# A change to a kernel

A Trainium2 kernel in raw Bass. Each change is traced through the code before it is run; then its result is given, and at the end why.

## The inputs

From the reference program:

~~~python
D_MODEL = 1024
BATCH = 1
SEQ = 256
DEPTH = 1
D_MIX = 2 * D_MODEL
ATTN_WIDTH = D_MIX // 2
SB_HEAD_DIM = 64
SB_HEADS = ATTN_WIDTH // SB_HEAD_DIM
SB_BLOCK = 128
SSD_WIDTH = D_MIX - ATTN_WIDTH
SSD_HEAD_DIM = 64
SSD_HEADS = SSD_WIDTH // SSD_HEAD_DIM
SSD_GROUPS = 2
SSD_STATE = 128
SSD_CONV_K = 4
SSD_CHUNK = 128
SSD_CONV_CH = SSD_WIDTH + 2 * SSD_GROUPS * SSD_STATE
IN_SPLITS = (ATTN_WIDTH, ATTN_WIDTH, ATTN_WIDTH, SSD_WIDTH, SSD_WIDTH,
             SSD_GROUPS * SSD_STATE, SSD_GROUPS * SSD_STATE, SSD_HEADS)
D_IN = sum(IN_SPLITS)
MEM_LEN = 256
XA_HEADS = 4
XA_HEAD_DIM = D_MODEL // XA_HEADS
D_FF = 2816
EPS = 1e-6
ATTN_HEADS = 8
ATTN_KV_HEADS = 2
ATTN_GROUP = ATTN_HEADS // ATTN_KV_HEADS
ATTN_HEAD_DIM = 64
ATTN_WIDTH_2 = ATTN_HEADS * ATTN_HEAD_DIM
KV_WIDTH = ATTN_KV_HEADS * ATTN_HEAD_DIM
WINDOW = 128
ATTN_BLOCK = 128
HGRN_HEADS = 4
HGRN_DK = 128
HGRN_DV = 128
HGRN_WIDTH = HGRN_HEADS * HGRN_DK
HGRN_V_WIDTH = HGRN_HEADS * HGRN_DV
def setup_inputs(seed=0):
    out = dict(first_inputs(seed))
    for name, value in second_inputs(seed + 1).items():
        if name != "x":
            out[name + "_2"] = value
    return out
def setup_inputs(seed=0):
    import zlib
    import numpy as np
    out = dict(_drawn_inputs(seed))
    spreads = {}
    factors = {'ffn1_pre_g': 2.783,
     'ffn1_post_g': 3.715,
     'conv_b': 3.043,
     'ssd_norm_g': 3.923,
     'attn_norm_g': 4.078,
     'mix_post_g': 3.105,
     'xa_pre_g': 3.593,
     'xa_post_g': 3.559,
     'ffn2_pre_g': 4.792,
     'ffn2_post_g': 16.88,
     'norm_mix_g_2': 5.718,
     'attn_sinks_2': 109.515,
     'hgrn_lb_logits_2': 8.0,
     'hgrn_norm_g_2': 8.0,
     'norm_ffn_g_2': 31.904,
     'norm_final_g_2': 23.091}
    for name, (base, spread) in spreads.items():
        noise = np.random.default_rng([zlib.crc32(name.encode()), seed]).standard_normal(out[name].shape)
        drawn = base * np.exp(spread * noise) if base else spread * noise
        out[name] = __import__('jax').numpy.asarray(drawn.astype(out[name].dtype))
    for name, factor in factors.items():
        out[name] = (out[name] * factor).astype(out[name].dtype)
    return out
~~~

## The kernel

This version passes the check below. Parts that the changes do not touch are left out, as marked.

~~~python
import collections
import math
from contextlib import ExitStack
import concourse.bass as bass
from concourse import mybir
F32 = mybir.dt.float32
U32 = mybir.dt.uint32
I32 = mybir.dt.int32
F32R = mybir.dt.float32r
ALU = mybir.AluOpType
ACT = mybir.ActivationFunctionType
AX = mybir.AxisListType
P = 128
D = 1024
T = 256
EPS = 1e-6
NRAW = 4
# ... lines 18 to 29 left out
        self.engine, self.own, self.n, self.met, self.named = engine, own, 0, {}, {}
    def wait_ge(self, sem, value):
        if self.met.get(sem, 0) < value:
            self.met[sem] = value
            self.engine.wait_ge(sem, value)
    def mark(self, name=""):
        self.n += 1
        self.named.setdefault(name, []).append(self.n)
        return 1
    def nth(self, name, k):
        return self.named[name][k - 1] if k > 0 else 0
# ... lines 41 to 43 left out
def weight_plan(A):
    plan, first = [], {}
    def cols(name, w, a, n, kt=8):
        first.setdefault(name, len(plan))
        per = 2048 // kt
        for c in range(a, a + n, per):
            plan.append(w.rearrange("(c p) n -> p c n", p=P)[:, :, c:c + per])
    def rows(name, w, j0, n):
        first.setdefault(name, len(plan))
        for j in range(j0, j0 + n, 2):
            plan.append(w.rearrange("(j p) n -> p j n", p=P)[:, j:j + 2, :])
    def ffn(name, wgu, wd):
        for i in range(NFF):
            cols(name, wgu, i * 256, 256)
            cols(name, wgu, 2816 + i * 256, 256)
            if i:
# ... lines 60 to 66 stand in the diff
    cols("kv", kv, 0, 512)
    for i in range(4):
        rows("w_out", wo, 2 * i, 2)
        cols("kv", kv, 512 + 256 * i, 256)
    rows("w_out", wo, 8, 8)
    cols("kv", kv, 1536, 512)
    cols("wq", A["xa_wq"][0], 0, 1024)
# ... lines 74 to 84 stand in the diff
    cols("w_in_2", w2, 4608, 256)
    cols("proj", A["w_attn_proj_2"][0], 0, 1024, 4)
    cols("proj", A["w_hgrn_proj_2"][0], 0, 1024, 4)
    rows("w_out_2_rest", A["w_out_2"][0], 2, 6)
    cols("peer_q", A["w_peer_q_2"][0], 0, 2048)
    return plan, first
def body(nc, ctx, A, out):
    S = Signals(nc, ctx)
    pe, act, dve = Lane(nc.tensor, S["tensor"]), Lane(nc.scalar, S["scalar"]), Lane(nc.vector, S["vector"])
    pool, sp = Lane(nc.gpsimd, None), Lane(nc.sync, None)
    plan, first = weight_plan(A)
    def sb(name, shape, dt=F32):
        return ctx.enter_context(nc.sbuf_tensor(name, shape, dt))
    H = sb("H", [P, 2, D])
    XN = sb("XN", [P, 2, D])
    JA = sb("JA", [P, D])
    GB = sb("GB", [P, 2, D])
# ... lines 102 to 108 left out
    with ExitStack() as early:
        YY, XH, XL = [early.enter_context(nc.sbuf_tensor(n, [P, k, T], F32R)) for n, k in (("YY", 32), ("XH", 8), ("XL", 8))]
        WH, WL = [early.enter_context(nc.sbuf_tensor(n, [P, NCONV, 2048], F32R)) for n in ("WH", "WL")]
    GS = sb("GS", [P, 20, D])
    ps = ctx.enter_context(nc.psum_tensor("ps", [P, 8, 512], F32))
    bank = [ps[:, i, :] for i in range(8)]
    pair = [ps[:, 2 * i:2 * i + 2, :].rearrange("p a b -> p (a b)") for i in range(4)]
    xn_ps = (pair[3], pair[0])
    NT = (XH[:, :, :], XL[:, :, :])
    ident, ones, negtri, negones, tri_le, tri_gt, bt_le, bt_gt = [cst[:, i, :] for i in range(8)]
# ... lines 119 to 129 left out
    def two(v):
        return v.rearrange("p (a b) -> p a b", a=2)
# ... lines 132 to 144 left out
    def pg(name, c):
        return PG[:, col[name] + c:col[name] + c + 1]
    ROWS = ("ffn1_post_g", "mix_post_g", "xa_post_g", "ffn2_post_g", "norm_ffn_g_2", "norm_final_g_2")
    dtb, alog, dsk, sink = sm(16), sm(16), sm(16), sm(8)
    ssq, rs, msq, half_c, eps_c = sm(2), sm(2), sm(2), sm(16), sm(1)
# ... lines 150 to 159 left out
    qT, kT, Z = ar(0, 8, 256), ar(2048, 8, 256), ar(4096, 2, D)
# ... lines 161 to 164 left out
    xc, xn, bn = ar(6144, 12, 256), ar(9216, 2, D), ar(11264, 256)
    xraw = [ar(11520 + 259 * i, 259) for i in range(3)]
    V = Y = XN
# ... lines 168 to 186 left out
    aq, ak, av = ar(0, 4, 256), ar(1024, 256), ar(1280, 2, 128)
    hq, kn, lf, hv, hg = ar(1536, 4, 256), ar(2560, 2, 512), ar(3584, 2, 512), ar(4608, 2, 512), ar(5632, 4, 256)
# ... lines 189 to 215 left out
    spots += [a2(D), ar(3072, D), ar(4096, D), ar(5120, D), LB[:, :, :].rearrange("p a b -> p (a b)")]
    EARLY = len(spots)
    spots += [GS[:, i, :] for i in range(8, 20)]
    spots += [RAW[:, i // 2, D * (i % 2):D * (i % 2) + D] for i in range(8)]
    assert at[0] <= 14604
    NORM = {n: i for i, n in enumerate(("ffn1_pre", "ffn1_post", "mix_pre", "mem", "ssd", "ssd1", "mix_post", "xa_pre",
# ... lines 222 to 227 stand in the diff
    MEM = first["mem"]
    NSPLIT = len(plan) - 1
    def load_of(k):
        return k if k < MEM else k + 1
    WBUF = [(WH[:, i, :], WL[:, i, :]) for i in range(NCONV)]
    WBUF += [tuple(YY[:, a:a + 8, :].rearrange("p a b -> p (a b)") for a in (b, b + 8)) for b in (16, 0)]
# ... lines 234 to 241 left out
    at_bank = {}
# ... lines 243 to 248 left out
        SCHEDULE += [("items", range(j, t)), ("tile", (i, 0)), ("items", range(t, t + 2)), ("tile", (i, 1)),
                     ("items", range(t + 2, t + 4)), ("evict", i), ("items", range(t + 4, t + 5)), ("scores", i),
                     ("items", range(t + 5, t + 7)), ("keep", i)]
# ... lines 252 to 266 left out
        for table, row in (("U", j), ("V", j - LAG)):
# ... lines 268 to 284 left out
    def pe_program():
        freed = [(S["const"], 0)] * 8
# ... lines 287 to 293 left out
        ball, b47, b03, b45 = ring(*range(8)), ring(4, 5, 6, 7), ring(0, 1, 2, 3), ring(4, 5)
# ... lines 295 to 301 left out
        def mm3x(out_, w, x, start, stop):
            mm(out_, x[0], w[0], start, False)
            mm(out_, x[1], w[0], False, False)
            return mm(out_, x[0], w[1], False, stop)
        def wait_warm(b, n):
            pe.wait_ge(*freed[b])
            pe.wait_ge(S["const"], 13)
            for _ in range(n):
                mm(bank[b], ident, cst[:, 4:8, :].rearrange("p a b -> p (a b)"), True)
        def piece(kt, gone_by):
            k = taken[0]
            taken[0] += 1
            gone[k] = gone_by
            pe.wait_ge(S["lo"], k + 1)
            return operand(k, kt)
        def operand(k, kt):
            return [x.rearrange("p (k n) -> p k n", k=kt) for x in WBUF[buf_of[k]]]
        def wcols(w, c, a, n):
            return w[0][:, c, a:a + n], w[1][:, c, a:a + n]
        def xtok(x, c, half):
            return [v[:, c, half * 128:half * 128 + 128] for v in x]
        def tile2(i, w, nt, done, n):
            for r in range(2):
                for c in range(8):
                    pe.wait_ge(S["turned"], 4 * nt + c // 2 + 1)
                    ins = mm3(bank[i][:, r * 256:r * 256 + 256], wcols(w, c, r * 128, 128),
                              (XH[:, c, :], XL[:, c, :]), c == 0, c == 7)
            ins.then_inc(pe.own, pe.mark(done))
        def nat2(i, w, nt, done, n):
            for half in range(2):
                for c in range(8):
                    pe.wait_ge(S["turned"], 4 * nt + c // 2 + 1)
# ... lines 334 to 339 stand in the diff
                i = at_bank[done, n0 + j] = banks()
                pe.wait_ge(*freed[i])
                kind(i, w, nt, done, n0 + j)
                freed[i] = evicted(j)
                yield j
# ... lines 345 to 357 left out
        def turn(src, name, ready, n, banks):
            q = TURN[name]
            for pr in range(4):
                i = at_bank["turn", q, pr] = banks()
                pe.wait_ge(*freed[i])
                pe.wait_ge(S[ready], n)
                pe.wait_ge(S["const"], 6)
                for cc in range(2):
                    for half in range(2):
                        c = 2 * pr + cc
                        ins = nc.tensor.transpose(bank[i][:, cc * 256 + half * 128:cc * 256 + half * 128 + 128],
                                                  src[:, half, c * 128:(c + 1) * 128], ident)
                ins.then_inc(pe.own, pe.mark("tr"))
                freed[i] = (S["turned"], 4 * q + pr + 1)
        def ffn(name, nt):
# ... lines 373 to 376 left out
            for i in range(NFF):
                bb = [b47(), b47()]
                for q in range(2):
                    w = piece(8, ("gate_mm", NFF * f + i + 1) if q == 0 else ("gu", 22 * f + 2 * i + 2))
                    for r in range(2):
                        at_bank["gu", 22 * f + 2 * i + r] = bb[r]
                        pe.wait_ge(*freed[bb[r]])
                        for c in range(8):
                            pe.wait_ge(S["turned"], 4 * nt + c // 2 + 1)
# ... lines 386 to 396 left out
            for i in range(4):
                freed[i] = (S["post_g"], 2 * POST[name] + i // 2 + 1)
        pe.wait_ge(S["const"], 6)
        pe.wait_ge(S["gains"], 16 * 12)
        nc.tensor.transpose(bank[7][:, 0:n_rows1], AR[0:n_rows1, 0:128], ident[0:n_rows1, 0:n_rows1])
        nc.tensor.transpose(bank[7][:, 112:160], AR[0:48, 128:256], ident[0:48, 0:48]).then_inc(pe.own, pe.mark("gain_t"))
# ... lines 403 to 416 stand in the diff
            pe.wait_ge(S["const"], 13)
            if j == 0:
                pe.wait_ge(*freed[7])
            mm(bank[7][:, 0:256], ones, sqb, j == 0, j == 7).then_inc(pe.own, pe.mark("att_sum"))
            freed[7] = (S["rb_sqrt"], 1)
        def at_values(h):
            i, o = h % 2, 64 * (h % 2)
            pe.wait_ge(S["a_masked"], h + 1)
            pe.wait_ge(S["v_out"], 4)
# ... lines 426 to 428 left out
            mm(bank[6][o:o + 64, 128:256], V[:, 1, 64 * h:64 * h + 64], at_[i][:, 256:384], False).then_inc(pe.own, pe.mark("att_pv"))
# ... lines 430 to 438 left out
        def at_scores(h):
# ... lines 440 to 442 left out
            pe.wait_ge(S["q_out"], 4)
            pe.wait_ge(S["k_out"], 4)
# ... lines 445 to 461 left out
        for j in product(tile2, 6, nt, b45, "win", 16, lambda j: (S["x_out"], 2 * j + 2)):
# ... lines 463 to 470 left out
        freed[i] = (S["dt_in"], 1)
# ... lines 472 to 474 left out
        for half in range(2):
# ... lines 476 to 499 left out
        freed[i] = (S["xt_out"], 5)
# ... lines 501 to 505 left out
        freed[i] = (S["da"], 1)
# ... lines 507 to 513 left out
        freed[i] = (S["cb"], 1)
# ... lines 515 to 580 left out
        for jp in range(5, 8):
# ... lines 582 to 587 left out
        for _ in product(tile2, 4, TURN["xa"], b03, "xq_mm", 0, lambda j: (S["xq"], j + 1)):
            pass
        for half in range(2):
# ... lines 591 to 603 left out
        for half in range(2):
# ... lines 605 to 627 left out
            freed[i] = (S["o_lo"], h + 1)
        for jp in range(4):
            accumulate("wo", jp, 4, oT, 2 * jp, "o_lo", jp + 1)
        for i in range(4):
            freed[i] = (S["post_g"], 2 * POST["xa"] + i // 2 + 1)
        wait_warm(4, 7)
# ... lines 634 to 645 stand in the diff
        for half in range(2):
            for c in range(8):
                ins = mm3x(bank[i][:, 256 + half * 128:384 + half * 128], wcols(w, c, 128, 128), xtok(NT, c, half),
                           c == 0, c == 7)
        ins.then_inc(pe.own, pe.mark("win2"))
        freed[i] = (S["akv"], 1)
# ... lines 652 to 661 left out
        for h in range(8):
            o, j = 64 * (h // 4), h % 4
            i = at_bank["s", h] = ball()
            pe.wait_ge(*freed[i])
            pe.wait_ge(S["aq"], 2)
            pe.wait_ge(S["akv"], 1)
            mm(bank[i][:, 0:128], aq[o:o + 64, j, 0:128], ak[o:o + 64, 0:128], True)
            mm(bank[i][:, 128:384], aq[o:o + 64, j, 128:256], ak[o:o + 64, 0:256], False).then_inc(pe.own, pe.mark("s_mm"))
# ... lines 670 to 676 stand in the diff
        for _ in product(tile2, 2, nt, ball, "win2", 7, lambda j: (S["hq"], j + 1)):
            pass
        for _ in product(tile2, 2, nt, ball, "win2", 9, lambda j: (S["hg"], j + 1)):
            pass
        for h in range(8):
# ... lines 682 to 686 left out
            nc.tensor.transpose(bank[i][:, 256:384], S0[:, h, :], ident).then_inc(pe.own, pe.mark("p_t"))
            freed[i] = (S["pT2_a"] if h % 2 else S["pT2_d"], h // 2 + 1)
        for jp in range(2):
# ... lines 690 to 702 left out
        for jp in range(2):
# ... lines 704 to 723 left out
        for half in range(2):
# ... lines 725 to 744 left out
        for _ in product(tile2, 1, nt, b67, "win2", 11, lambda j: (S["ga"], 1)):
            pass
        for half in range(2):
# ... lines 748 to 763 left out
        for j in product(tile2, 3, nt, b67, "win2", 12, lambda j: (S["ga"], j + 2)):
            across(j + 1)
            additions(j + 1)
        for j in product(tile2, 4, nt, b67, "win2", 15, lambda j: (S["gh"], j + 1)):
# ... lines 768 to 772 left out
        for jp in range(2):
# ... lines 774 to 808 left out
        def turn_half(half):
            for q in range(2):
                i = at_bank["turn_half", half, q] = b45()
                pe.wait_ge(*freed[i])
                pe.wait_ge(S["xn"], 2 * PRE["peer"] + half + 1)
                for r in range(4):
                    ins = nc.tensor.transpose(bank[i][:, r * 128:r * 128 + 128],
                                              xn2[half][:, (4 * q + r) * 128:(4 * q + r + 1) * 128], ident)
                ins.then_inc(pe.own, pe.mark("tr_half"))
                freed[i] = (S["turned"], 4 * TURN["peer"] + 2 * half + q + 1)
        add_h(0)
        for jp in range(4):
# ... lines 821 to 909 left out
    for n, src in enumerate(plan):
# ... lines 911 to 917 left out
    def act_program():
        cursor = [0]
        def hi():
            k = DVE_HI.stop if cursor[0] in DVE_HI else cursor[0]
            cursor[0] = k + 1
            n = load_of(k)
            v, kt = raw_view(n)
            act.wait_ge(S["raw%d" % (n % NRAW)], raw_at[n])
            if before_in_buf(k) is not None:
                act.wait_ge(pe.own, pe.nth(*gone[before_in_buf(k)]))
            nc.scalar.activation(conv(0, k, kt), v, ACT.Copy).then_inc(act.own, act.mark("hi"))
        def square(name, half, src, to, sem, n, junk=JA):
            q = 2 * NORM[name] + half
            act.wait_ge(sem, n)
            act.wait_ge(act.own, act.nth("ssq", q))
            nc.scalar.activation(junk[:, 0:src.shape[-1]], src, ACT.Square, accum_out=to).then_inc(act.own, act.mark("ssq"))
        def prenorm(name, n):
            for half in range(2):
                square(name + "_pre", half, H[:, half, :], ssq[:, half:half + 1], S["post"], n + half)
        def postnorm(name):
            for half in range(2):
                square(name + "_post", half, pair[half], ssq[:, half:half + 1], pe.own,
                       pe.nth("acc", 2 * ACC_END[name] - 1 + half))
        def turn(name, gain):
            q = TURN[name]
            for pr in range(4):
                b = bank[at_bank["turn", q, pr]]
                act.wait_ge(pe.own, pe.nth("tr", 4 * q + pr + 1))
                act.wait_ge(S["pg"], 1)
                for cc in range(2):
                    c = 2 * pr + cc
# ... lines 949 to 954 stand in the diff
                    act.wait_ge(S["lb_max"], 1)
                    nc.scalar.activation(lt[:, 0:2, :], lt[:, 0:2, :], ACT.Exp).then_inc(act.own, act.mark("lb_exp"))
                hi()
                hi()
                for r in range(2):
# ... lines 960 to 965 left out
                    if i >= 3:
                        act.wait_ge(pe.own, pe.nth("acc", 2 * (ACC["ffn2" if f else "ffn1"] + i - 3) + 2))
                    nc.scalar.activation(YY[:, 4 * (i % 3) + r, :], sgu[j % 4], ACT.Copy).then_inc(act.own, act.mark("ghi"))
# ... lines 969 to 971 left out
        nc.scalar.dma_start(H[:, 1, :], A["x"][0, P:2 * P, :]).then_inc(S["x1"], 16)
        for name, n in GAINS:
            nc.scalar.dma_start(AR[col[name]:col[name] + n, 0:128],
                                A[name][0].rearrange("(c p) -> c p", p=P)).then_inc(S["gains"], 16)
        nc.scalar.dma_start(AR[0:48, 128:256], A["conv_w"][0].rearrange("k (c p) -> (k c) p", p=P)).then_inc(S["gains"], 16)
# ... lines 977 to 979 left out
        turn("ffn1", "ffn1_pre_g")
        for v, name, n in ((dtb, "dt_bias", 16), (alog, "a_log", 16), (dsk, "d_skip", 16), (sink, "attn_sinks_2", 8)):
            nc.scalar.dma_start(v, A[name][0].unsqueeze(0).broadcast_to([P, n])).then_inc(S["head_rows"], 16)
        nc.scalar.dma_start(LB[:, :, :], A["hgrn_lb_logits_2"].unsqueeze(0).broadcast_to([P, 2, 512])).then_inc(S["head_rows"], 16)
        ffn(0)
# ... lines 985 to 997 stand in the diff
        def attend(i):
            for h in (2 * i - 4, 2 * i - 3):
                if 0 <= h < 16 and h % 2:
                    act.wait_ge(pe.own, pe.nth("att_pv", h + 1))
                    nc.scalar.activation(qT[:, h // 2, :], bank[6][:, 0:256], ACT.Copy)
# ... lines 1003 to 1012 left out
            for h in (2 * i, 2 * i + 1):
# ... lines 1014 to 1018 left out
                nc.scalar.activation(e, e, ACT.Exp, scale=-1.0).then_inc(act.own, act.mark())
# ... lines 1020 to 1023 left out
        for j in range(4):
            act.wait_ge(pe.own, pe.nth("win", 12 + j + 1))
# ... lines 1026 to 1050 left out
        nc.scalar.activation(dtmp, dtmp, ACT.Exp, scale=-1.0).then_inc(act.own, act.mark())
# ... lines 1052 to 1089 left out
        def turn_y(i):
            c, g = i // 2, i % 2
            act.wait_ge(pe.own, pe.nth("yt", i + 1))
            for r in range(4):
                j = 4 * g + r
                ins = nc.scalar.activation(catB[0][:, j, c * 128:c * 128 + 128],
                                           bank[at_bank["yt", i]][:, r * 128:r * 128 + 128], ACT.Copy,
                                           scale=pg("ssd_norm_g", j))
# ... lines 1098 to 1119 left out
        for _ in range(3):
# ... lines 1121 to 1128 left out
        for j in range(4):
            hi()
            act.wait_ge(pe.own, pe.nth("xq_mm", j + 1))
            nc.scalar.activation(qTm[:, 2 * j:2 * j + 2, :], two(bank[at_bank["xq_mm", j]]), ACT.Copy,
                                 scale=0.0625).then_inc(S["xq"], 1)
        for half in range(2):
# ... lines 1135 to 1141 left out
        for h in (1, 3):
            act.wait_ge(pe.own, pe.nth("pt", h + 1))
            nc.scalar.activation(pT[:, 2 * h:2 * h + 2, :], two(bank[at_bank["pt", h]]), ACT.Copy).then_inc(S["pT_a"], 1)
        for h in range(4):
            act.wait_ge(pe.own, pe.nth("xo", h + 1))
            nc.scalar.activation(oT[0][:, 2 * h:2 * h + 2, :], two(bank[at_bank["xo", h]]), ACT.Copy).then_inc(act.own, act.mark("o_hi"))
            if h < 2:
                hi()
        for _ in range(2):
            hi()
        postnorm("xa")
        prenorm("ffn2", 2 * POST["xa"] + 1)
        turn("ffn2", "ffn2_pre_g")
# ... lines 1155 to 1182 stand in the diff
            nc.scalar.activation(hv[:, :, 256 * j:256 * j + 256], two(bank[at_bank["win2", 5 + j]]),
                                 ACT.Copy).then_inc(S["hv"], 1)
            mx, sm_, _, es = scr[j]
            act.wait_ge(S["s_mx"], j + 1)
            nc.scalar.activation(es, es, ACT.Exp)
# ... lines 1188 to 1191 left out
        for j in range(4):
# ... lines 1193 to 1195 left out
            act.wait_ge(pe.own, pe.nth("win2", 8 + j))
            nc.scalar.activation(dst[:, 2 * (j % 2):2 * (j % 2) + 2, :], two(bank[at_bank["win2", 7 + j]]),
                                 ACT.Silu).then_inc(S["hq" if j < 2 else "hg"], 1)
            if j == 2:
                for i in range(2):
                    ll = lf[:, :, 256 * i:256 * i + 256]
                    act.wait_ge(S["kn"], i + 1)
                    nc.scalar.activation(ll, ll, ACT.Ln).then_inc(S["lf"], 1)
        for h in range(1, 8, 2):
            act.wait_ge(pe.own, pe.nth("p_t", h + 1))
            nc.scalar.activation(pT2[:, h, :, :], bank[at_bank["p_t", h]][:, 0:384].rearrange("p (a b) -> p a b", a=3),
                                 ACT.Copy).then_inc(S["pT2_a"], 1)
        for jp in range(2):
            act.wait_ge(pe.own, pe.nth("ya_mm", jp + 1))
            nc.scalar.activation(ya[0][:, 2 * jp:2 * jp + 2, :], two(bank[at_bank["ya", jp]]), ACT.Copy).then_inc(act.own, act.mark("ya_hi"))
        for jp in range(2):
# ... lines 1212 to 1216 left out
        for half in range(2):
# ... lines 1218 to 1229 left out
        for jp in range(2):
# ... lines 1231 to 1233 left out
        for jp in range(2):
# ... lines 1235 to 1237 left out
        for jp in range(2):
            act.wait_ge(S["ob_ln"], jp + 1)
            nc.scalar.activation(rb[jp], rb[jp], ACT.Exp, scale=-0.5).then_inc(act.own, act.mark("rb"))
        for jp in range(2):
# ... lines 1242 to 1249 left out
        def turn_half(half):
            for q in range(2):
                act.wait_ge(pe.own, pe.nth("tr_half", 2 * half + q + 1))
                nc.scalar.activation(XH[:, 4 * q:4 * q + 4, half * 128:half * 128 + 128],
                                     four(bank[at_bank["turn_half", half, q]]), ACT.Copy).then_inc(act.own, act.mark("tr_half"))
# ... lines 1255 to 1345 left out
    def dve_program():
        cursor = [0]
        def lo():
            k = cursor[0]
            cursor[0] += 1
            n = load_of(k)
            v, kt = raw_view(n)
            if k in DVE_HI:
                dve.wait_ge(S["raw%d" % (n % NRAW)], raw_at[n])
                dve.wait_ge(pe.own, pe.nth(*gone[before_in_buf(k)]))
                nc.vector.tensor_copy(conv(0, k, kt), v).then_inc(dve.own, dve.mark())
                dve.wait_ge(dve.own, dve.n)
            else:
                dve.wait_ge(act.own, act.nth("hi", k + 1 - (len(DVE_HI) if k >= DVE_HI.stop else 0)))
            nc.vector.tensor_tensor(conv(1, k, kt), v, conv(0, k, kt).bitcast(F32), ALU.subtract).then_inc(S["lo"], 1)
        def mean_sq(name, half, ms, ss, n, coef=1.0):
            dve.wait_ge(act.own, act.nth("ssq", 2 * NORM[name] + half + 1))
            nc.vector.tensor_scalar(ms, ss, 1.0 / (n * coef * coef), EPS / (coef * coef), ALU.mult,
                                    ALU.add).then_inc(dve.own, dve.mark("msq"))
        def prenorm(name):
            for half in range(2):
                mean_sq(name + "_pre", half, msq[:, half:half + 1], ssq[:, half:half + 1], D)
                dve.wait_ge(S["rstd"], 2 * NORM[name + "_pre"] + half + 1)
                nc.vector.tensor_scalar(XN[:, half, :], H[:, half, :], rs[:, half:half + 1], None,
                                        ALU.mult).then_inc(S["xn"], 1)
        def postnorm(name, row, coef):
            for half in range(2):
                mean_sq(name + "_post", half, msq[:, half:half + 1], ssq[:, half:half + 1], D, coef)
                dve.wait_ge(S["row%d" % (row % 2)], 16 * (row // 2 + 1))
                nc.vector.tensor_tensor(XN[:, half, :], pair[half], GB[:, row % 2, :], ALU.mult).then_inc(S["post_g"], 1)
                dve.wait_ge(S["rstd"], 2 * NORM[name + "_post"] + half + 1)
# ... lines 1377 to 1387 stand in the diff
                    if gain:
                        ins = nc.vector.scalar_tensor_tensor(out=XL[:, c, :], in0=src, scalar=pg(gain, c), in1=h_,
                                                             op0=ALU.mult, op1=ALU.subtract)
                    else:
                        ins = nc.vector.tensor_tensor(XL[:, c, :], src, h_, ALU.subtract)
                ins.then_inc(S["turned"], 1)
        def ffn(f):
            bound = iter(()) if f else forget_bound()
            for i in range(NFF):
# ... lines 1397 to 1400 left out
                for r in range(2):
# ... lines 1402 to 1409 left out
                    nc.vector.tensor_tensor(YY[:, a + 2, :], sgu[j % 4], YY[:, a, :].bitcast(F32),
                                            ALU.subtract).then_inc(S["gsplit"], 1)
# ... lines 1412 to 1414 left out
        def forget_bound():
# ... lines 1416 to 1418 left out
            nc.vector.tensor_tensor(lt[:, 0:2, :], LB[:, :, :], lt[:, 2, :].unsqueeze(1).broadcast_to([P, 2, 512]),
                                    ALU.subtract).then_inc(S["lb_max"], 1)
            yield
            dve.wait_ge(act.own, act.nth("lb_exp", 1))
            nc.vector.tensor_tensor(lt[:, 1, :], lt[:, 0, :], lt[:, 1, :], ALU.add).then_inc(dve.own, dve.mark())
# ... lines 1424 to 1430 left out
            nc.vector.tensor_scalar(LB[:, 1, :], LB[:, 0, :], -1.0, 1.0, ALU.mult, ALU.add).then_inc(S["lb"], 1)
        prenorm("ffn1")
        dve.wait_ge(pe.own, pe.nth("gain_t", 1))
        nc.vector.tensor_copy(PG[:, 0:n_rows1], bank[7][:, 0:n_rows1])
        nc.vector.tensor_copy(PG[:, 112:160], bank[7][:, 112:160]).then_inc(S["pg"], 1)
        lo()
# ... lines 1437 to 1455 stand in the diff
            if i >= 8:
                return
            for h in (2 * i, 2 * i + 1):
                dve.wait_ge(act.own, act.nth("att_ln", h + 1))
                dve.wait_ge(pe.own, pe.nth("att_log", h - 1))
                nc.vector.scalar_tensor_tensor(out=sp_[h % 2], in0=bank[at_bank["att", h]][:, 0:384], scalar=0.0,
                                               in1=ee[h % 2], op0=ALU.max, op1=ALU.add).then_inc(S["sp_pos"], 1)
# ... lines 1463 to 1465 left out
        for j in range(6):
            if j < 5:
                lo()
            else:
                for half in range(2):
                    mean_sq("mem", half, msm[:, half:half + 1], ssm[:, half:half + 1], D)
                    dve.wait_ge(S["rstd"], 2 * NORM["mem"] + half + 1)
                    nc.vector.tensor_scalar(M0[:, half, :], M0[:, half, :], rsm[:, half:half + 1], None,
                                            ALU.mult).then_inc(S["mn"], 1)
            for c in (2 * j, 2 * j + 1):
                x = xraw[c % 3]
                dve.wait_ge(S["x_out"], c + 1)
                nc.vector.tensor_scalar(xc[:, c, :], x[:, 0:256], pg("conv_w0", c), pg("conv_b", c), ALU.mult,
                                        ALU.add).then_inc(dve.own, dve.mark())
# ... lines 1480 to 1595 left out
        for _ in range(3):
# ... lines 1597 to 1604 left out
        for half in range(2):
# ... lines 1606 to 1611 left out
        for half in range(2):
            _, sm_, rc, _ = scr[half]
# ... lines 1614 to 1620 left out
        for h in (0, 2):
            dve.wait_ge(pe.own, pe.nth("pt", h + 1))
            nc.vector.tensor_copy(pT[:, 2 * h:2 * h + 2, :], two(bank[at_bank["pt", h]])).then_inc(S["pT_d"], 1)
        for h in range(4):
            dve.wait_ge(act.own, act.nth("o_hi", h + 1))
            nc.vector.tensor_tensor(oT[1][:, 2 * h:2 * h + 2, :], two(bank[at_bank["xo", h]]),
                                    oT[0][:, 2 * h:2 * h + 2, :].bitcast(F32), ALU.subtract).then_inc(S["o_lo"], 1)
            if h < 2:
                lo()
        for _ in range(2):
            lo()
        postnorm("xa", 2, 1.0)
        prenorm("ffn2")
        turn("ffn2", "ffn2_pre_g")
        dve.wait_ge(S["mask"], 5)
        for h in range(8):
            ins = nc.vector.scalar_tensor_tensor(out=bias[:, h, :], in0=df, scalar=-(2.0 ** -(h + 1)), in1=ng,
# ... lines 1638 to 1646 stand in the diff
        for h in range(8):
            b = bank[at_bank["s", h]]
            dve.wait_ge(pe.own, pe.nth("s_mm", h + 1))
            nc.vector.tensor_tensor(S0[:, h, :], b[:, 0:128], bias[:, h, 128:256], ALU.add)
            nc.vector.tensor_tensor(S1[:, h, :], b[:, 128:384], bias[:, h, :], ALU.add).then_inc(S["s_add"], 1)
        dve.wait_ge(S["lb"], 1)
        def forget(j):
            lb = LB[:, 0, 256 * j:256 * j + 256].unsqueeze(1).broadcast_to([P, 2, 256])
            om = LB[:, 1, 256 * j:256 * j + 256].unsqueeze(1).broadcast_to([P, 2, 256])
            kk, ll = kn[:, :, 256 * j:256 * j + 256], lf[:, :, 256 * j:256 * j + 256]
            dve.wait_ge(S["f_sig"], j + 1)
            nc.vector.tensor_tensor(kk, kk, om, ALU.mult).then_inc(dve.own, dve.mark())
            dve.wait_ge(dve.own, dve.n)
            nc.vector.tensor_tensor(ll, kk, lb, ALU.add).then_inc(dve.own, dve.mark())
            dve.wait_ge(dve.own, dve.n)
            nc.vector.tensor_scalar(kk, ll, -1.0, 1.0, ALU.mult, ALU.add).then_inc(S["kn"], 1)
        def row_max(half):
            mx, _, _, es = scr[half]
# ... lines 1665 to 1672 left out
        def divide(half):
            _, sm_, rc, es = scr[half]
# ... lines 1675 to 1701 left out
        for jp in range(2):
# ... lines 1703 to 1705 left out
        for jp in range(2):
# ... lines 1707 to 1712 left out
        for half in range(2):
# ... lines 1714 to 1736 left out
        for jp in range(2):
# ... lines 1738 to 1776 left out
        def turn_half(half):
            for q in range(2):
                o = slice(half * 128, half * 128 + 128)
                dve.wait_ge(act.own, act.nth("tr_half", 2 * half + q + 1))
                nc.vector.tensor_tensor(XL[:, 4 * q:4 * q + 4, o], four(bank[at_bank["turn_half", half, q]]),
                                        XH[:, 4 * q:4 * q + 4, o].bitcast(F32), ALU.subtract).then_inc(S["turned"], 1)
# ... lines 1783 to 1922 left out
    def pool_program():
# ... lines 1924 to 1926 left out
        def rstd(name, half, dst, src):
            pool.wait_ge(S["const"], 15)
            pool.wait_ge(dve.own, dve.nth("msq", 2 * NORM[name] + half + 1))
            nc.gpsimd.tensor_tensor(dst, src, half_c[:, 0:1], ALU.pow).then_inc(S["rstd"], 1)
# ... lines 1931 to 1969 left out
        for half in range(2):
# ... lines 1971 to 1998 left out
        for jp in range(2):
# ... lines 2000 to 2003 left out
        for half in range(2):
# ... lines 2005 to 2011 left out
        for what, n in SCHEDULE:
            if what != "items":
                continue
            for j in n:
                for name, table, row in (("U", A["peer_u_2"][0], j), ("V", A["peer_v_2"][0], j - LAG)):
# ... lines 2017 to 2019 left out
                    s, _ = slot[name, row]
# ... lines 2021 to 2031 left out
    def sp_program():
        nc.sync.dma_start(H[:, 0, :], A["x"][0, 0:P, :]).then_inc(S["x0"], 16)
        def load(n):
            s, src = n % NRAW, plan[n]
# ... lines 2036 to 2045 left out
            v, _ = raw_view(n)
            nc.sync.dma_start(v, src).then_inc(S["raw%d" % s], 16)
        def row_gain(i):
            src = A[ROWS[i]] if ROWS[i] == "norm_final_g_2" else A[ROWS[i]][0]
# ... lines 2050 to 2102 left out
~~~

## The check

Each version is built for the chip and then run in the instruction-level simulator with its race detector on. The run must end, and the outputs must be finite and agree with the reference within bounds. A version can fail by a data race, a semaphore race, a deadlock, NaN or inf, wrong values, a read of memory that it has not written, or a refusal by the build. The simulator fills memory that was never written with NaN and refuses most reads of bytes that still belong to an earlier tile.

## Change 1, to the kernel above

~~~diff
--- before.py
+++ after.py
@@ -60,7 +60,8 @@
                 rows(name, wd, 2 * i - 2, 2)
         rows(name, wd, 2 * NFF - 2, 2)
     ffn("ffn1", A["ffn1_w_gu"][0], A["ffn1_w_down"][0])
-    cols("w_in", A["w_in"][0], 0, 5632)
+    for a, n in ((2048, 256), (0, 2048), (2304, 3328)):
+        cols("w_in", A["w_in"][0], a, n)
     first["mem"] = len(plan)
     plan.append(A["mem"][0].rearrange("(h p) d -> p h d", p=P))
     kv, wo = A["xa_wkv"][0], A["w_out"][0]
@@ -74,11 +75,11 @@
     rows("wo", A["xa_wo"][0], 0, 8)
     ffn("ffn2", A["ffn2_w_gu"][0], A["ffn2_w_down"][0])
     w2 = A["w_in_2"][0]
-    first["w_in_2"] = len(plan)
+    cols("w_in_2", w2, 1280, 256)
     for jp in range(2):
         plan.append(tuple(w2.rearrange("(c p) n -> p c n", p=P)[:, :, a:a + 128] for a in (jp * 128, 256 + jp * 128)))
     cols("w_in_2", w2, 512, 256)
-    cols("w_in_2", w2, 1280, 1024)
+    cols("w_in_2", w2, 1536, 768)
     cols("w_in_2", w2, 768, 512)
     cols("w_in_2", w2, 2304, 2304)
     rows("w_out_2", A["w_out_2"][0], 0, 2)
@@ -222,6 +223,7 @@
                                         "xa_post", "ffn2_pre", "ffn2_post", "mix2_pre", "peer", "final"))}
     PRE = {"ffn1": 0, "mix": 1, "xa": 2, "ffn2": 3, "mix2": 4, "peer": 5}
     POST = {"ffn1": 0, "mix": 1, "xa": 2, "ffn2": 3}
+    BY_HALF = {"mix": 0, "mix2": 1}
     TURN = {"ffn1": 0, "mix": 1, "mem": 2, "xa": 3, "ffn2": 4, "mix2": 5, "peer": 6}
     ACC = {"ffn1": 0, "w_out": 11, "wo": 19, "ffn2": 23}
     ACC_END = {"ffn1": 11, "mix": 19, "xa": 23, "ffn2": 34}
@@ -334,6 +336,36 @@
                     ins = mm3x(bank[i][:, half * 256:half * 256 + 256], wcols(w, c, 0, 256), xtok(NT, c, half),
                                c == 0, c == 7)
             ins.then_inc(pe.own, pe.mark(done))
+        def turn_half(name, half):
+            q = TURN[name]
+            for r in range(2):
+                i = at_bank["turn", q, 2 * half + r] = ball()
+                pe.wait_ge(*freed[i])
+                pe.wait_ge(S["xn"], 2 * PRE[name] + half + 1)
+                pe.wait_ge(S["const"], 6)
+                for cc in range(4):
+                    c = 4 * r + cc
+                    ins = nc.tensor.transpose(bank[i][:, cc * 128:cc * 128 + 128], XN[:, half, c * 128:(c + 1) * 128], ident)
+                ins.then_inc(pe.own, pe.mark("tr"))
+                n = 4 * BY_HALF[name] + 2 * r + 2
+                freed[i] = (S["turned"], 4 * q + 2 * r + 2) if half else (S["turned0"], n)
+        def by_half(name, done, evicted):
+            turn_half(name, 0)
+            w = piece(8, (done, 1))
+            i = at_bank[done, 0] = ball()
+            pe.wait_ge(*freed[i])
+            for half in range(2):
+                for c in range(8):
+                    if half:
+                        pe.wait_ge(S["turned"], 4 * TURN[name] + c // 2 + 1)
+                    else:
+                        pe.wait_ge(S["turned0"], 4 * BY_HALF[name] + c // 2 + 1)
+                        if c == 4:
+                            turn_half(name, 1)
+                    ins = mm3x(bank[i][:, half * 256:half * 256 + 256], wcols(w, c, 0, 256), xtok(NT, c, half),
+                               c == 0, c == 7)
+            ins.then_inc(pe.own, pe.mark(done))
+            freed[i] = (S[evicted], 1)
         def product(kind, n, nt, banks, done, n0, evicted):
             for j in range(n):
                 w = piece(8, (done, n0 + j + 1))
@@ -403,14 +435,14 @@
         freed[7] = (S["pg"], 1)
         turn(XN, "ffn1", "xn", 2 * PRE["ffn1"] + 2, ball)
         ffn("ffn1", TURN["ffn1"])
-        wait_warm(4, 7)
+        wait_warm(4, 5)
         nt = TURN["mix"]
-        turn(XN, "mix", "xn", 2 * PRE["mix"] + 2, ball)
-        for _ in product(tile2, 4, nt, ball, "win", 0, lambda j: (S["q_out"], j + 1)):
+        by_half("mix", "win", "v_out")
+        for _ in product(tile2, 4, nt, ball, "win", 1, lambda j: (S["q_out"], j + 1)):
             pass
-        for _ in product(tile2, 4, nt, ball, "win", 4, lambda j: (S["k_out"], j + 1)):
+        for _ in product(tile2, 4, nt, ball, "win", 5, lambda j: (S["k_out"], j + 1)):
             pass
-        for _ in product(nat2, 4, nt, ball, "win", 8, lambda j: (S["v_out"], j + 1)):
+        for _ in product(nat2, 3, nt, ball, "win", 9, lambda j: (S["v_out"], j + 2)):
             pass
         def at_sum(j):
             pe.wait_ge(S["att_sq"], j + 1)
@@ -634,12 +666,12 @@
         turn(XN, "ffn2", "xn", 2 * PRE["ffn2"] + 2, b03)
         ffn("ffn2", TURN["ffn2"])
         nt = TURN["mix2"]
-        wait_warm(4, 7)
-        turn(XN, "mix2", "xn", 2 * PRE["mix2"] + 2, ball)
-        for _ in product(tile2, 2, nt, ball, "win2", 0, lambda j: (S["aq"], j + 1)):
+        wait_warm(4, 5)
+        by_half("mix2", "win2", "f_sig")
+        for _ in product(tile2, 2, nt, ball, "win2", 1, lambda j: (S["aq"], j + 1)):
             pass
-        w = piece(8, ("win2", 3))
-        i = at_bank["win2", 2] = ball()
+        w = piece(8, ("win2", 4))
+        i = at_bank["win2", 3] = ball()
         pe.wait_ge(*freed[i])
         for c in range(8):
             mm3(bank[i][:, 0:256], wcols(w, c, 0, 128), (XH[:, c, :], XL[:, c, :]), c == 0, c == 7)
@@ -670,7 +702,7 @@
             freed[i] = (S["s_add"], h + 1)
         turn_keys(2)
         turn_keys(3)
-        for _ in product(nat2, 2, nt, ball, "win2", 3, lambda j: (S["f_sig"], j + 1)):
+        for _ in product(nat2, 1, nt, ball, "win2", 4, lambda j: (S["f_sig"], 2)):
             pass
         for _ in product(nat2, 2, nt, ball, "win2", 5, lambda j: (S["hv"], j + 1)):
             pass
@@ -949,6 +981,15 @@
                     ins = nc.scalar.activation(XH[:, c, :], b[:, cc * 256:cc * 256 + 256], ACT.Copy,
                                                scale=pg(gain, c) if gain else 1.0)
                 ins.then_inc(act.own, act.mark("tr_hi"))
+        def turn_half(name, gain, half):
+            q = 4 * TURN[name] + 2 * half
+            for c in range(8):
+                act.wait_ge(pe.own, pe.nth("tr", q + c // 4 + 1))
+                ins = nc.scalar.activation(XH[:, c, half * 128:half * 128 + 128],
+                                           bank[at_bank["turn", TURN[name], 2 * half + c // 4]][:, c % 4 * 128:c % 4 * 128 + 128],
+                                           ACT.Copy, scale=pg(gain, c))
+                if c % 2:
+                    ins.then_inc(act.own, act.mark("trh_hi"))
         def ffn(f):
             for i in range(NFF):
                 if f == 0 and i == 3:
@@ -985,13 +1026,15 @@
         postnorm("ffn1")
         prenorm("mix", 2 * POST["ffn1"] + 1)
         nc.scalar.dma_start(wdt, A["w_in"][0].rearrange("(c p) n -> p c n", p=P)[:, :, 5632:5648]).then_inc(S["wdt"], 16)
-        turn("mix", "mix_pre_g")
+        turn_half("mix", "mix_pre_g", 0)
+        turn_half("mix", "mix_pre_g", 1)
+        hi()
         for j in range(4):
             hi()
-            act.wait_ge(pe.own, pe.nth("win", j + 1))
-            nc.scalar.activation(qT[:, 2 * j:2 * j + 2, :], two(bank[at_bank["win", j]]), ACT.Copy,
+            act.wait_ge(pe.own, pe.nth("win", j + 2))
+            nc.scalar.activation(qT[:, 2 * j:2 * j + 2, :], two(bank[at_bank["win", j + 1]]), ACT.Copy,
                                  scale=0.125).then_inc(S["q_out"], 1)
-        for j in range(8):
+        for j in range(7):
             hi()
         act.wait_ge(S["wdt"], 16)
         nc.scalar.activation(wdt_[0], wdt, ACT.Copy).then_inc(act.own, act.mark("wdt_hi"))
@@ -1155,28 +1198,32 @@
         ffn(1)
         postnorm("ffn2")
         prenorm("mix2", 2 * POST["ffn2"] + 1)
-        turn("mix2", "norm_mix_g_2")
+        turn_half("mix2", "norm_mix_g_2", 0)
+        turn_half("mix2", "norm_mix_g_2", 1)
         nc.scalar.dma_start(keys, A["peer_keys_2"][0].rearrange("a h n d -> n (a h) d")).then_inc(S["keys"], 16)
+        def forget(j):
+            n = (0, 4)[j]
+            act.wait_ge(pe.own, pe.nth("win2", n + 1))
+            nc.scalar.activation(kn[:, :, 256 * j:256 * j + 256], two(bank[at_bank["win2", n]]), ACT.Sigmoid).then_inc(S["f_sig"], 1)
+        hi()
+        forget(0)
         for jp in range(2):
             hi()
-            act.wait_ge(pe.own, pe.nth("win2", jp + 1))
-            nc.scalar.activation(aq[:, 2 * jp:2 * jp + 2, :], two(bank[at_bank["win2", jp]]), ACT.Copy,
+            act.wait_ge(pe.own, pe.nth("win2", jp + 2))
+            nc.scalar.activation(aq[:, 2 * jp:2 * jp + 2, :], two(bank[at_bank["win2", jp + 1]]), ACT.Copy,
                                  scale=0.125).then_inc(S["aq"], 1)
         def turn_keys(q):
             act.wait_ge(pe.own, pe.nth("key_t", q + 1))
             nc.scalar.activation(keys[:, 4 * q:4 * q + 4, :], four(bank[at_bank["key_t", q]]), ACT.Copy).then_inc(S["keysT"], 1)
         hi()
-        act.wait_ge(pe.own, pe.nth("win2", 3))
-        nc.scalar.activation(ak, bank[at_bank["win2", 2]][:, 0:256], ACT.Copy)
-        nc.scalar.activation(av, two(bank[at_bank["win2", 2]][:, 256:512]), ACT.Copy).then_inc(S["akv"], 1)
+        act.wait_ge(pe.own, pe.nth("win2", 4))
+        nc.scalar.activation(ak, bank[at_bank["win2", 3]][:, 0:256], ACT.Copy)
+        nc.scalar.activation(av, two(bank[at_bank["win2", 3]][:, 256:512]), ACT.Copy).then_inc(S["akv"], 1)
         hi()
         for q in range(4):
             turn_keys(q)
-        for j in range(2):
-            hi()
-            act.wait_ge(pe.own, pe.nth("win2", 4 + j))
-            nc.scalar.activation(kn[:, :, 256 * j:256 * j + 256], two(bank[at_bank["win2", 3 + j]]),
-                                 ACT.Sigmoid).then_inc(S["f_sig"], 1)
+        hi()
+        forget(1)
         for j in range(2):
             hi()
             act.wait_ge(pe.own, pe.nth("win2", 6 + j))
@@ -1377,11 +1424,47 @@
                 dve.wait_ge(S["post_g"], 2 * POST[name] + half + 1)
                 nc.vector.scalar_tensor_tensor(out=H[:, half, :], in0=XN[:, half, :], scalar=rs[:, half:half + 1],
                                                in1=H[:, half, :], op0=ALU.mult, op1=ALU.add).then_inc(S["post"], 1)
+        def between(post, row, coef, pre, gain):
+            def ms(name, half, c=1.0):
+                mean_sq(name, half, msq[:, half:half + 1], ssq[:, half:half + 1], D, c)
+            def added(half):
+                dve.wait_ge(S["rstd"], 2 * NORM[post + "_post"] + half + 1)
+                dve.wait_ge(S["post_g"], 2 * POST[post] + half + 1)
+                nc.vector.scalar_tensor_tensor(out=H[:, half, :], in0=XN[:, half, :], scalar=rs[:, half:half + 1],
+                                               in1=H[:, half, :], op0=ALU.mult, op1=ALU.add).then_inc(S["post"], 1)
+            def normed(half):
+                dve.wait_ge(S["rstd"], 2 * NORM[pre + "_pre"] + half + 1)
+                nc.vector.tensor_scalar(XN[:, half, :], H[:, half, :], rs[:, half:half + 1], None,
+                                        ALU.mult).then_inc(S["xn"], 1)
+            def turned(half, pairs):
+                for pr in pairs:
+                    dve.wait_ge(act.own, act.nth("trh_hi", 8 * BY_HALF[pre] + 4 * half + pr + 1))
+                    for c in (2 * pr, 2 * pr + 1):
+                        h_ = XH[:, c, half * 128:half * 128 + 128].bitcast(F32)
+                        src = bank[at_bank["turn", TURN[pre], 2 * half + c // 4]][:, c % 4 * 128:c % 4 * 128 + 128]
+                        ins = nc.vector.scalar_tensor_tensor(out=XL[:, c, half * 128:half * 128 + 128], in0=src,
+                                                             scalar=pg(gain, c), in1=h_, op0=ALU.mult, op1=ALU.subtract)
+                    ins.then_inc(S["turned"] if half else S["turned0"], 1)
+            for half in range(2):
+                ms(post + "_post", half, coef)
+                dve.wait_ge(S["row%d" % (row % 2)], 16 * (row // 2 + 1))
+                nc.vector.tensor_tensor(XN[:, half, :], pair[half], GB[:, row % 2, :], ALU.mult).then_inc(S["post_g"], 1)
+                if half == 0:
+                    added(0)
+            ms(pre + "_pre", 0)
+            added(1)
+            normed(0)
+            ms(pre + "_pre", 1)
+            turned(0, (0,))
+            normed(1)
+            turned(0, (1, 2, 3))
+            turned(1, range(4))
         def turn(name, gain):
             q = TURN[name]
+            whole = q - sum(TURN[n] < q for n in BY_HALF)
             for pr in range(4):
                 b = bank[at_bank["turn", q, pr]]
-                dve.wait_ge(act.own, act.nth("tr_hi", 4 * q + pr + 1))
+                dve.wait_ge(act.own, act.nth("tr_hi", 4 * whole + pr + 1))
                 for cc in range(2):
                     c = 2 * pr + cc
                     h_, src = XH[:, c, :].bitcast(F32), b[:, cc * 256:cc * 256 + 256]
@@ -1437,19 +1520,22 @@
         dve.wait_ge(S["pg"], 1)
         turn("ffn1", "ffn1_pre_g")
         ffn(0)
-        postnorm("ffn1", 0, 0.5)
-        prenorm("mix")
-        turn("mix", "mix_pre_g")
+        between("ffn1", 0, 0.5, "mix", "mix_pre_g")
+        def values(j):
+            n = (0, 9, 10, 11)[j]
+            dve.wait_ge(pe.own, pe.nth("win", n + 1))
+            nc.vector.tensor_copy(V[:, :, 256 * j:256 * j + 256], two(bank[at_bank["win", n]])).then_inc(S["v_out"], 1)
+        lo()
+        values(0)
         for j in range(4):
             lo()
         for j in range(4):
             lo()
-            dve.wait_ge(pe.own, pe.nth("win", 4 + j + 1))
-            nc.vector.tensor_copy(kT[:, 2 * j:2 * j + 2, :], two(bank[at_bank["win", 4 + j]])).then_inc(S["k_out"], 1)
-        for j in range(4):
+            dve.wait_ge(pe.own, pe.nth("win", 5 + j + 1))
+            nc.vector.tensor_copy(kT[:, 2 * j:2 * j + 2, :], two(bank[at_bank["win", 5 + j]])).then_inc(S["k_out"], 1)
+        for j in range(1, 4):
             lo()
-            dve.wait_ge(pe.own, pe.nth("win", 8 + j + 1))
-            nc.vector.tensor_copy(V[:, :, 256 * j:256 * j + 256], two(bank[at_bank["win", 8 + j]])).then_inc(S["v_out"], 1)
+            values(j)
         dve.wait_ge(act.own, act.nth("wdt_hi", 1))
         nc.vector.tensor_tensor(wdt_[1], wdt, wdt_[0].bitcast(F32), ALU.subtract).then_inc(S["wdt"], 1)
         def attend(i):
@@ -1638,9 +1724,7 @@
                                                  op0=ALU.mult, op1=ALU.add)
         ins.then_inc(S["bias"], 1)
         ffn(1)
-        postnorm("ffn2", 3, 0.5)
-        prenorm("mix2")
-        turn("mix2", "norm_mix_g_2")
+        between("ffn2", 3, 0.5, "mix2", "norm_mix_g_2")
         for _ in range(3):
             lo()
         dve.wait_ge(S["bias"], 1)
~~~

### Trace

1. The diff, hunk by hunk.
- weight_plan: `w_in` columns 2048–2303 come first. `w_in_2` columns 1280–1535 come before the two tuple loads, and 1536 begins a run of 768.
- Tables: new `BY_HALF`.
- PE: new `turn_half` (two banks per half, four 128-column transposes each) and `by_half`. `win` and `win2` are renumbered, and `wait_warm` is 5 instead of 7.
- ACT: new `turn_half` with mark `trh_hi`; `forget(j)`; moved `hi()` calls.
- DVE: `between` replaces postnorm, prenorm and turn twice. `whole` rescales `tr_hi`, and `values(j)` is new.

2. Plan against consumers. `cols("w_in", ..., a, n)` runs 1 + 8 + 13 = 22 pieces, the same total as 5632/256. PE consumes v0, then q 1–4, k 5–8, v 9–11, so the next is 12, which the unchanged `"win", 16` call agrees with. For `w_in_2` the order is f0, q pair 0, q pair 1, the 512 block, f1 (1536), then 1792 and 2048. PE takes win2 0, 1–2, 3, 4, 5–6. The columns match. `freed` for v is `v_out` 1, then j+2 = 2, 3, 4, and `at_values` waits for 4.

3. Does a conversion come too late? `by_half` calls `piece` before `turn_half(name, 1)`, and `piece` waits `S["lo"]`. DVE's next `lo()` comes after `turned(1, range(4))`, which needs that second transpose. The answer depends on whether the piece was converted ahead. One `lo()` stands before `turn("ffn1", ...)` on DVE, and on ACT the body of ffn has an unconditional `hi()` pair per trip, so a lead of one piece fits. The x loop, six pieces with `if j < 5: lo()`, fits a lead too. The full counts in ffn are left out. With a lead of one, mix begins with piece 0 ready. In mix2 the `range(3)` then covers pieces 1–3, which is what the scores need (f0, q, q, akv). The printed lines do not establish a deadlock.

4. `between`, statistics. The DVE mark order stays post0, post1, pre0, pre1, so `dve.nth("msq", 2 * NORM[name] + half + 1)` still names the right marks. `ms(pre, 0)` overwrites `msq[:,0]` after `added(0)` waited for post0's `rstd`, so the Pool has read it. Pool then overwrites `rs[:,0]`. Its last reader `added(0)` finished, because `ms(pre, 0)` waits for `ssq`, whose square waits `S["post"]`. Half 1 has the same chain through `added(1)`. `normed(0)` reads H half 0, whose write is ordered by that chain as well. The Trainium skill states that a Vector read of the preceding Vector result needs a semaphore, and each of these has one.

5. Semaphore counts. For mix (TURN 1, BY_HALF 0): `tr` is marked 5, 6 for half 0 and 7, 8 for half 1. ACT waits `q + c//4 + 1` with q = 4 or 6, giving 5, 6 and 7, 8. `trh_hi` is 1–4 and 5–8, and 9–16 for mix2 through `8 * BY_HALF[pre]`. `turned0` goes to 4, then 8; `turned` to 8 after mix, as before. `whole` for mem is 2 − 1 = 1 and for ffn2 is 4 − 1 = 3, which matches the `tr_hi` marks of the remaining calls. No count disagrees.

6. V is XN. `values(0)` overwrites `XN[:, :, 0:256]`. It waits `win` 1, which PE marks after both halves' transposes of XN, and matmuls complete in order. This closes. XH half 1 written by ACT while PE reads XH half 0 is disjoint in columns 128–255 against 0–127.

7. PSUM banks in `by_half`. The matmul bank and the four transpose banks come from `ball()`, so five different banks. Each waits `freed`; banks 0–3 after ffn wait on `post_g`, set after ACT's square (`mean_sq` waits for `ssq` first). Both halves of the product begin with their own start flag, and the first group is complete before the second clears the bits. PE-side use is ordered.

8. Who reads a transpose bank, and when? Half 0, r = 0 fills one bank, 4 × 128 fp32 columns = 2048 bytes, with chunks c = 0..3. ACT runs c = 0 and c = 1, and at `if c % 2:` increments `trh_hi` to 1. It continues at once with c = 2 and c = 3, reading columns 256–511 of the same bank; its only wait is `tr`, already met. DVE `turned(0, (0,))` waits for exactly `trh_hi` 1 and then reads chunks 0 and 1 of that bank. Does anything hold ACT's c = 2 back until DVE finishes, or DVE until c = 3? No wait does. The accesses are unordered, on two engines, over all four quadrants of one bank.

9. The weight of step 8. The Trainium skill's PSUM page says two engines on one bank and quadrant collide even when both only read and the columns are disjoint, raising `PSUM_COLLISION` and returning wrong data. The replaced `turn` put each pair in its own bank: ACT read all of it, signalled, then DVE read it while ACT moved to the next bank. The later `turn_half` for peer also reads a whole bank in one activation before signalling. The new layout puts two signalled pairs in one bank. The pattern recurs at pr = 2 (c = 4, 5 against 6, 7), in half 1, and in mix2.

10. Other new accesses. `forget(0)` writes `kn` before the key transposes. The printed arena offsets 2560–3583 do not overlap aq, ak or av; other users in left-out lines are not visible. The operands are legal: ACT and DVE read fp32 PSUM and write SBUF. `freed` for win2 0 is `f_sig` 1, set by that sigmoid.

11. Forecast. The values, counts and SBUF orderings hold as far as printed. The conversion lead of step 3 could hide a hang, though the printed signs favour a lead. The fault that shows in printed lines is the unordered ACT and DVE access to one transpose bank in mix, first met at `trh_hi` 1. A checker that ignores two reads would let it through, so a pass stays possible, but a PSUM bank conflict is the likelier first report.

Verdict before the run: it fails with a data race (chance of passing: 43 in 100).

### Result

The version failed with a data race.

~~~text
PsumBankConflict: PSUM bank conflict (core 0): DVE READ(ps) and the earlier Activation READ(ps) both use PSUM bank 4, partitions 0-31, and nothing orders them: the earlier instruction is Activation instruction #116 and engine DVE is only synchronized with Activation instructions through #114.
Prior Instruction I-8704 : ACT Activation out=[dt.float32r@XH_set+768:[[2048, 128], [1, 128]]] in=[dt.float32@ps_set+2432:[[4096, 128], [1, 128]], 0, dt.float32@PG_set+11:[[160, 128], [1, 1]], 0] func=ActivationFunctionType.Copy  update:S[scalar]++1
Current Instruction I-10516 : DVE TensorScalarPtr wait:S[scalar]>=90 out=[dt.float32r@XL_set:[[2048, 128], [1, 128]]] in=[dt.float32@ps_set+2048:[[4096, 128], [1, 128]], dt.float32@PG_set+8:[[160, 128], [1, 1]], dt.float32@XH_set:[[2048, 128], [1, 128]]] op0=AluOpType.mult reverse0=False op1=AluOpType.subtract reverse1=False apply_transpose=False is_tensor_scalar_addr=False is_scalar_tensor_tensor=True is_tensor_tensor_scan=False negate_second_output=False 
~~~

## Trying a fix

Step 8 found it: ACT's c = 3 copy, #116 at `ps_set+2432` (bank 4's start 2048 plus 384), is unordered with DVE's pr = 0 read at `ps_set+2048`. The wait `S[scalar]>=90` covers ACT only through #114, c = 1. DVE must wait for the bank's second mark, in both halves and both uses.

~~~diff
--- before.py
+++ after.py
@@ -1439,5 +1439,5 @@
             def turned(half, pairs):
                 for pr in pairs:
-                    dve.wait_ge(act.own, act.nth("trh_hi", 8 * BY_HALF[pre] + 4 * half + pr + 1))
+                    dve.wait_ge(act.own, act.nth("trh_hi", 8 * BY_HALF[pre] + 4 * half + pr // 2 * 2 + 2))
                     for c in (2 * pr, 2 * pr + 1):
                         h_ = XH[:, c, half * 128:half * 128 + 128].bitcast(F32)
~~~

Pairs 0 and 1 now wait for mark 2 of their half, pairs 2 and 3 for mark 4, so ACT has left a bank before DVE enters it. ACT's copies wait only for `tr`, and half 0 needs nothing from half 1, so no cycle appears. `turned0`, `turned` and `freed` keep their counts. What remains is the conversion lead and the left-out code for the moved tuple loads, either of which could hide a second fault; a pass is the likelier outcome. Chance of passing: 80 in 100.

The patched version passed the check.

The pass confirms that waiting for each bank's second `trh_hi` mark removes the conflict in both halves and both uses; the patched version was not run on a chip. The patch is a cure that keeps the two-bank layout. It gives up the overlap of DVE's first pair with ACT's second pair of the same bank, which is what the rule forbids. Giving each pair its own bank in PE's `turn_half`, with the `freed` counts adjusted to match, is another way to keep these reads apart with a pair-by-pair handover.

## Why change 1 failed

The deciding rule comes from the Trainium skill's PSUM page: accesses by two engines to one bank and quadrant must be ordered, reads against reads and disjoint columns included. Before the change, the old `turn` protected these lines: one `tr_hi` mark covered all of ACT's reads of a bank.

A run on a chip would go wrong if the reads overlapped: the page measures `PSUM_COLLISION` (status 1004) and wrong data for ScalarE and VectorE reads together.

The trace in hindsight. The forecast was right. Step 8 decided it, and step 9 supplied the read-against-read rule; the message confirms both.

Step 3 rested on left-out counts in ffn. The patched version moves no `piece`, `hi()` or `lo()` call and its run ends, so this order does not hang. Step 10's arena overlap also rested on left-out lines; no overlap was reported in the passing run.

To carry over. When a transpose is repacked so that one PSUM bank holds several separately signalled pieces, check that the signal the second engine waits for comes after the first engine's last access to that whole bank, reads included.
